# A change to a kernel

A Trainium2 kernel in raw Bass. Each change is traced through the code before it is run; then its result is given, and at the end why.

## The inputs

From the reference program:

~~~python
D_MODEL = 1024
BATCH = 1
SEQ = 256
DEPTH = 2
CHUNK = 64
D_PLE = 256
N_EVEN = (DEPTH + 1) // 2
N_ODD = DEPTH // 2
D_FF = 2816
A_HEADS = 8
A_KV_HEADS = 2
A_GROUP = A_HEADS // A_KV_HEADS
A_HEAD_DIM = 64
A_WIDTH = A_HEADS * A_HEAD_DIM
A_KV_WIDTH = A_KV_HEADS * A_HEAD_DIM
A_WINDOW = 128
A_PREV_CHUNKS = A_WINDOW // CHUNK
B_WIDTH = 512
B_BLOCKS = 8
B_BLOCK = B_WIDTH // B_BLOCKS
B_CONV = 4
RG_C = 8.0
AB_PROJ = A_WIDTH + 2 * A_KV_WIDTH + 2 * B_WIDTH
C_HEADS = 8
C_HEAD_DIM = 128
C_WIDTH = C_HEADS * C_HEAD_DIM
C_CONV = 4
C_PROJ = 4 * C_WIDTH + 2 * C_HEADS
DN_ALPHA = (2.0 * DEPTH) ** 0.25
DN_BETA = (8.0 * DEPTH) ** -0.25
LN_EPS = 1e-5
NORM_EPS = 1e-6
NEG = -1e30
GRID_W = 64
CTX_LEN = 256
HEAD_DIM = 64
A_GROUP_2 = A_HEADS // A_KV_HEADS
B_HEADS = 8
NA_ROWS = 8
NA_COLS = 16
Q_BLOCK = 128
ROPE_THETA = 10000.0
MLA_HEADS = 16
MLA_Q_LORA = 768
MLA_KV_LORA = 256
MLA_NOPE_DIM = 64
MLA_ROPE_DIM = 32
MLA_V_DIM = 64
CONV_WIDTH = 3
N_MOD = 6
EPS = 1e-6
def setup_inputs(seed=0):
    out = dict(first_inputs(seed))
    for name, value in second_inputs(seed + 1).items():
        if name != "x":
            out[name + "_2"] = value
    return out
def setup_inputs(seed=0):
    import zlib
    import numpy as np
    out = dict(_drawn_inputs(seed))
    spreads = {}
    factors = {'ple_bg': 8.0,
     'a_sinks': 8.0,
     'b_conv_b': 5.25,
     'b_ba': 8.0,
     'b_bx': 8.0,
     'c_norm_g': 8.0,
     'ctx_2': 5.83,
     'l0_q_gain_2': 8.0,
     'l0_k_gain_2': 8.0,
     'l0_rpb_2': 27.446,
     'l0_ln1_b_2': 2.795,
     'l0_conv_b_2': 8.0,
     'l0_ln2_b_2': 2.795,
     'l1_cq_gain_2': 8.0,
     'l1_ckv_gain_2': 8.0,
     'l1_w_uq_2': 5.629,
     'l1_ln1_b_2': 2.929,
     'l1_conv_b_2': 36.611,
     'l1_ln2_b_2': 2.867}
    for name, (base, spread) in spreads.items():
        noise = np.random.default_rng([zlib.crc32(name.encode()), seed]).standard_normal(out[name].shape)
        drawn = base * np.exp(spread * noise) if base else spread * noise
        out[name] = jnp.asarray(drawn.astype(out[name].dtype))
    for name, factor in factors.items():
        out[name] = (out[name] * factor).astype(out[name].dtype)
    return out
~~~

## The kernel

This version passes the check below. Parts that the changes do not touch are left out, as marked.

~~~python
from contextlib import ExitStack
import numpy as np
import concourse.bass as bass
from concourse import mybir
F32 = mybir.dt.float32
F32R = mybir.dt.float32r
ACT = mybir.ActivationFunctionType
ALU = mybir.AluOpType
AX = mybir.AxisListType
P = 128
D = 1024
KC = D // P
T = 256
F = 2816
NT = F // P
# ... lines 16 to 18 left out
ALPHA = 4.0 ** 0.25
# ... lines 20 to 71 left out
FFNS = ["ffn1_0", "ffn2_0", "ffn1_1", "ffn2_1", "l0", "l1"]
# ... lines 73 to 170 left out
LNS = ["ffn1_0", "ab", "ffn2_0", "ffn1_1", "c", "ffn2_1", "l0_1x", "l0_1c", "l0_2x", "l0_2c", "l1_1", "l1_2"]
Z0 = {"ffn1_0": 0, "ab": 8, "ffn2_0": 16, "ffn1_1": 24, "c": 32, "ffn2_1": 40, "l0_1x": 48, "l0_1c": 56, "l0_2": 64,
# ... lines 173 to 180 stand in the diff
ZIN = {k: i + 1 for i, k in enumerate(["ffn1_0", "ab", "ffn2_0", "ffn1_1", "c", "ffn2_1", "even", "l0_x", "l0_c",
                                       "odd", "l1"])}
XSPLITS = ["ffn1_0", "ab", "ab2", "ffn2_0", "ple0", "ffn1_1", "c", "c2", "ffn2_1", "ple1", "l0_x", "l0_c", "l1"]
ATT = [("ab", 8), ("e", 32), ("f", 16), ("m", 32)]
ATT0 = {"ab": 0, "e": 4, "f": 20, "m": 28}
class Steps:
    def __init__(self, sem, names):
        self.sem, self.names, self.done = sem, list(names), 0
# ... lines 189 to 192 left out
    def at(self, name):
        return self.sem, self.names.index(name) + 1
    def end(self):
        return self.sem, len(self.names)
def build_program(nc, wstream, params, consts, xin, cin, pin, wab, out):
    with ExitStack() as top:
        pe, act, dve, pool, sp = nc.tensor, nc.scalar, nc.vector, nc.gpsimd, nc.sync
        sem = lambda name: top.enter_context(nc.semaphore(name))
        place = [-(-nc.sbuf_base // 32) * 32]
        def put(name, shape, dtype=F32, over=None):
            size = 4 * int(np.prod(shape))
            if over is None:
                at = place[0]
                place[0] += -(-size // 32) * 32
                assert place[0] <= nc.sbuf_usable_end, (name, place[0], nc.sbuf_usable_end)
            else:
                base, off = over
                at, room = spots[base]
                assert off + size <= room, (name, off, size, room)
                at += off
            spots[name] = (at, size)
            return nc.alloc_sbuf_tensor_at(name, [P] + list(shape), dtype, offset=at)
        spots = {}
        ring = put("ring", [RING, SLOT])
        XH = put("XH", [8192])
        X, H = put("X", [2, KC, T], over=("XH", 0)), put("H", [2, KC, T], over=("XH", 16384))
        xc = put("xc", [2, KC, 2, T], F32R, ("XH", 0))
        xc_whole = put("xc_whole", [2, KC, 2, T], over=("XH", 0))
        Z = put("Z", [2, KC, T])
# ... lines 222 to 224 left out
        xs = put("xs", [KC, 2, T], F32R, ("big", 49152))
# ... lines 226 to 232 left out
        MOD = put("MOD", [2, 48, 2])
        rstd = put("rstd", [2 * T])
        lnv = put("lnv", [2 * T])
        hsc = put("hsc", [3, 4, T])
        hT, sg, cg = (put(n, [4, T], over=("hsc", 4096 * i)) for i, n in enumerate(("hT", "sg", "cg")))
        cond = put("cond", [KC, 16, 2])
        ada_stage = put("ada_stage", [4, 2 * P])
# ... lines 240 to 246 stand in the diff
        free = put("free", [3296])
# ... lines 248 to 250 left out
        def pcol(name, i=0, n=1):
            return PV[:, PCOL[name] + i:PCOL[name] + i + n]
        ident, mean, ones = const("ident"), const("mean"), const("ones")
        flat = lambda buf, k: buf[:, 2 * k:2 * k + 2, :].rearrange("p a n -> p (a n)")
        row = lambda b: ps[:, b, 0:T]
        four = lambda b: ps[:, b, :].rearrange("p (u n) -> p u n", u=4)
        in_params, in_x, in_consts, in_p, in_ctx, in_wab, out_done = (
            sem(n) for n in ("in_params", "in_x", "in_consts", "in_p", "in_ctx", "in_wab", "out_done"))
# ... lines 259 to 264 left out
        x_high, x_low = sem("x_high_done"), sem("x_low_done")
# ... lines 266 to 268 left out
        z_scaled, z_done, x_done = sem("z_scaled"), sem("z_done"), sem("x_done")
        mean_done, centred, squared, var_done = (sem(n) for n in ("mean_done", "centred", "squared", "var_done"))
# ... lines 271 to 276 stand in the diff
        scored, maxed, exped, normed = (sem("att_" + n) for n in ("scored", "maxed", "exped", "normed"))
# ... lines 278 to 303 left out
        def act_high(i):
            act.wait_ge(*loaded(TILES[i][0]))
            if PREV[i] is not None:
                name, value = TAKEN[PREV[i]]
                act.wait_ge(signal[name], value)
            act.activation(parts_of(i)[0], tile_of(i), ACT.Copy).then_inc(high_part, 1)
        def dve_low(i):
            hi, lo = parts_of(i)
            dve.wait_ge(high_part, i + 1)
            dve.tensor_tensor(lo, tile_of(i), hi.bitcast(F32), ALU.subtract).then_inc(low_part, 1)
        def act_xhigh(src):
            for c in range(0, KC, 2):
                act.activation(xs[:, c:c + 2, 0, :], src[:, c:c + 2, :], ACT.Copy).then_inc(x_high, 1)
# ... lines 317 to 323 left out
        def x_split(name):
            return x_low, 4 * (XSPLITS.index(name) + 1)
# ... lines 326 to 347 left out
        def x_parts(name):
            return 4 * XSPLITS.index(name)
# ... lines 350 to 408 left out
        def ln_half(name):
            return LN_HALF.get(name, 0)
        def ln_banks(name):
            return LN_BANKS.get(name, (4, 5))
        def ln_scratch(name):
            if LNS.index(name) < 6:
                return H[:, 1, 0:4, :], H[:, 0, :, :]
            return ln_sum[:, :, :], ln_sq[:, :, :]
        def ln_cols(name, c):
            n, j = LN_COLS.index(name[0:4]), ln_half(name)
            return (ln_col[:, n, k, c, j:j + 1] for k in range(2))
        def x_target(name, part, c):
            if name in ("l0_1x", "l0_1c"):
                return xc[:, ln_half(name), c, part, :]
            return xs[:, c, part, :]
        def x_whole(name, c):
            if name in ("l0_1x", "l0_1c"):
                return xc_whole[:, ln_half(name), c, 1, :]
            return xs_whole[:, c, 1, :]
        def pe_mean(name):
            for q in range(4):
                pe.wait_ge(z_paired, 4 * LNS.index(name) + q + 1)
                mm = pe.matmul(row(ln_banks(name)[0]), mean, ln_scratch(name)[0][:, q, :], start=(q == 0), stop=(q == 3))
# ... lines 432 to 448 stand in the diff
            dve.tensor_tensor(ln_scratch(name)[0][:, q, :], Z[:, j, 2 * q, :], Z[:, j, 2 * q + 1, :],
                              ALU.add).then_inc(z_paired, 1)
        def z_pair(name, q):
            return Z[:, ln_half(name), 2 * q:2 * q + 2, :]
        def spread(a):
            return a.unsqueeze(1).broadcast_to([P, 2, T])
        def dve_centre(name, q):
            if q == 0:
                dve.wait_ge(mean_done, LNS.index(name) + 1)
            z = z_pair(name, q)
            dve.tensor_tensor(z, z, spread(row(ln_banks(name)[0])), ALU.subtract).then_inc(centred, 1)
# ... lines 460 to 485 stand in the diff
            dve.wait_ge(low_whole, 8 * k + 2 * q + 2)
# ... lines 487 to 493 stand in the diff
                dve_centre(name, q)
            for q in range(4):
# ... lines 496 to 549 stand in the diff
                act.wait_ge(*x_split(X_AFTER[name]))
                act.wait_ge(x_high, x_parts(X_AFTER[name]) + 4)
            else:
                act.wait_ge(h_made, KC)
            for c in range(c0, c1):
                z = act.activation(Z[:, j, c, :], Z[:, j, c, :], ACT.Identity, scale=ln_res[:, n, 0, c:c + 1],
                                   bias=ln_res[:, n, 1, c:c + 1])
            if c1 == KC:
                z.then_inc(z_scaled, 1)
        def dve_ln_columns():
            for n, (g, b, layer, part) in enumerate((("l0_ln1g", "l0_ln1b", 0, 3), ("l0_ln2g", "l0_ln2b", 1, 0),
                                                     ("l1_ln1g", "l1_ln1b", 1, 3))):
                shift = MOD[:, layer, 8 * part:8 * part + 8, :]
                scale = MOD[:, layer, 8 * part + 8:8 * part + 16, :]
# ... lines 564 to 570 left out
        def pe_ffn(f, name):
# ... lines 572 to 584 left out
            def gate_up_first():
                pe.wait_ge(low_part, i0 + 2)
                for c in range(KC):
                    if c % 2 == 0:
                        pe.wait_ge(x_low, x_parts(name) + c // 2 + 1)
# ... lines 590 to 610 left out
        def act_ffn(f, name, src, conv=None, ahead=0, copies=0):
# ... lines 612 to 616 left out
            def hidden(t):
# ... lines 618 to 621 left out
                else:
                    v = NT * (f - 4) + t
                    act.activation(cg[:, k, :], gate, ACT.Identity, scale=pcol(f"l{conv}_cw", NT + t),
                                   bias=pcol(f"l{conv}_cb", t)).then_inc(conv_mid, 1)
# ... lines 626 to 630 left out
            for i in range(ahead, 5):
                act_high(i0 + i)
            hidden(0)
            if name == "l1":
# ... lines 635 to 642 stand in the diff
                    act_high(i0 + 3 * t + 3)
                    act_high(i0 + 3 * t + 4)
# ... lines 645 to 647 left out
        def dve_ffn(f, name, src, coef, conv=None, ahead=0):
# ... lines 649 to 651 left out
            def hidden(t):
# ... lines 653 to 665 left out
                dve.tensor_tensor(hl[:, t % 2, :], hT[:, k, :], hh[:, t % 2, :].bitcast(F32),
                                  ALU.subtract).then_inc(hidden_low, 1)
# ... lines 668 to 678 left out
            dve.wait_ge(z_scaled, ZIN[name])
# ... lines 680 to 754 left out
        def dve_attention(A, beside=()):
# ... lines 756 to 787 left out
        def act_attention(A, beside=()):
            n, G, base = A["n"], A["G"], ATT0[A["name"]]
            K = 1024 // G
            for i in range(n + 3):
# ... lines 792 to 799 left out
                if i < n:
# ... lines 801 to 806 left out
                    for m in range(G):
                        e = act.activation(A["pb"][i % 3][:, m * K:(m + 1) * K],
                                           ps[:, banks[m // per], (m % per) * K:(m % per + 1) * K], ACT.Exp,
                                           bias=nm[:, m:m + 1], accum_out=den[:, m:m + 1])
# ... lines 811 to 832 left out
        def ab_scores(i, banks):
# ... lines 834 to 837 left out
            bias = slot(n).rearrange("p (h g k) -> p h g k", g=2, k=T)
# ... lines 839 to 854 left out
        def pe_mixer_ab():
# ... lines 856 to 862 left out
            pe_two_tiles(t0, 0, 1, x_parts("ab"))
# ... lines 864 to 866 left out
            for t in range(3, 12):
# ... lines 868 to 870 left out
                if t == 10:
                    pe.wait_ge(in_wab, 16)
                    pe.wait_ge(ada_copied, ada["mm"] // KC)
                    pe.wait_ge(*lru_v.at("conv"))
# ... lines 875 to 880 stand in the diff
            pe.wait_ge(ab_out_a, 7)
# ... lines 882 to 884 left out
            for c in range(KC):
                i = TILE0["ab_out"] + c
                pe.wait_ge(x_low, 4 * XSPLITS.index("ab2") + c // 2 + 1)
                pe.wait_ge(low_part, i + 1)
                for o in range(KC):
                    y, w = ps[:, o // 2, (o % 2) * T:(o % 2 + 1) * T], BUF[i]
                    pe.matmul(y, wh[:, w, o, :], xs[:, c, 0, :], start=(c == 0 and o % 2 == 0), stop=False,
                              skip_group_check=True)
                    pe.matmul(y, wl[:, w, o, :], xs[:, c, 0, :], start=False, stop=False, skip_group_check=True)
                    mm = pe.matmul(y, wh[:, w, o, :], xs[:, c, 1, :], start=False, stop=(c == KC - 1),
                                   skip_group_check=True)
# ... lines 896 to 904 stand in the diff
                    act_high(t0 + t + 2)
# ... lines 906 to 909 left out
                if t == 9:
                    act.wait_ge(ab_out_v, 8)
                    act.activation(ab_y[:, 4:8, :], ab_bg[:, :, :], ACT.Square).then_inc(*lru_a("square"))
                if t >= 8:
                    act.wait_ge(*tile_done(t0 + t))
                    act.activation(ab_q[:, t - 8, :], row(t % 4), ACT.Copy, scale=0.125).then_inc(ab_out_a, 1)
                if t == 10:
                    act.wait_ge(*lru_v.at("cubic"))
                    act.activation(ab_y[:, 4:8, :], ab_y[:, 4:8, :], ACT.Tanh,
                                   scale=float(np.sqrt(2 / np.pi))).then_inc(*lru_a("tanh"))
                    for k in range(8):
                        act.wait_ge(lru_p, 2 * (k // 2) + 2)
                        dst, hb = ((ab_tr, ab_hba), (ab_ti, ab_hbx))[k // 4]
                        act.activation(dst[:, k % 4, :], ps[:, 4 + k // 2, (k % 2) * T:(k % 2 + 1) * T], ACT.Tanh,
                                       bias=hb[:, k % 4:k % 4 + 1], scale=0.5).then_inc(*lru_a(("gate", k)))
            act.wait_ge(*raw_tile("ab_in", 0))
            act.activation(ab_k[:, :], row(0), ACT.Copy).then_inc(ab_out_a, 1)
            for tt in range(2):
                act.wait_ge(*raw_tile("ab_in", 1 + tt))
# ... lines 929 to 933 left out
            def recurrence_root():
                act.wait_ge(*lru_v.at("neg"))
                act.activation(ab_la[:, :, :], ab_m1[:, :, :], ACT.Sqrt, scale=-1.0).then_inc(*lru_a("root"))
# ... lines 937 to 939 left out
            for q in range(4):
# ... lines 941 to 945 left out
                act.activation(xs[:, c, 0, :], ab_y[:, c, :], ACT.Copy).then_inc(x_high, 1)
# ... lines 947 to 951 left out
        def dve_mixer_ab():
            t0 = TILE0["ab_in"]
            def gate_columns():
                dve.tensor_scalar(ab_nsink, pcol("sink", 0, 8), -1.0, None, ALU.mult).then_inc(*lru_v("nsink"))
# ... lines 956 to 959 left out
            def convolve(t):
                xt = ab_xb[:, t, :]
                vdone(dve.tensor_scalar(xt, ab_bx[:, t, 0:T], pcol("b_cw", t), pcol("b_cb", t), ALU.mult, ALU.add))
                for tap in range(1, 4):
# ... lines 964 to 967 left out
                    elif t == 3:
# ... lines 969 to 972 left out
            z, bg = ab_y[:, 4:8, :], ab_bg[:, :, :]
# ... lines 974 to 979 stand in the diff
                    dve.wait_ge(*tile_done(t0 + t))
                    dst = ab_bx[:, t, 3:T + 3] if t < 4 else ab_bg[:, t - 4, :]
                    dve.tensor_copy(dst, row(t % 4)).then_inc(ab_out_v, 1)
# ... lines 983 to 1032 left out
            for c in range(KC):
                zc = Z[:, 0, c, :]
                dve.tensor_tensor(zc, zc, ps[:, c // 2, (c % 2) * T:(c % 2 + 1) * T], ALU.add).then_inc(z_done, 1)
                if c % 2:
                    dve_pair("ab", c // 2)
        def dve_add_branch(section, name, t, coef, half=0):
            if t == 0:
                dve.wait_ge(z_scaled, ZIN[{"l0_1x": "even", "l0_1c": "even", "l1_1": "odd"}.get(name, name)])
# ... lines 1041 to 1045 left out
            dve.scalar_tensor_tensor(z, row(t % 4), coef, z, ALU.mult, ALU.add).then_inc(z_done, 1)
# ... lines 1047 to 1060 left out
        def act_ple_proj(i, part):
            for k in (2 * part, 2 * part + 1):
                act.wait_ge(*raw_tile(f"ple_p_{i}", 2 * k + 1))
                act.activation(flat(ple_pp, k), ps[:, (6, 7, 0, 1)[k], :], ACT.Copy).then_inc(ple_proj, 1)
        def pe_ple(i):
# ... lines 1066 to 1072 left out
                if t % 2:
                    pe_ada(8)
# ... lines 1075 to 1080 stand in the diff
            act.wait_ge(ple_bias, i + 1)
            for t in range(8):
                act.wait_ge(*tile_done(t0 + t))
                act.activation(ple_th[:, t, :], row(PLE_BANK[t % 4]), ACT.Tanh, scale=0.5,
                               bias=ple_hb[:, i, t:t + 1]).then_inc(ple_gate, 1)
# ... lines 1086 to 1089 left out
        def dve_ple(i):
            t0 = TILE0[f"ple_g_{i}"]
# ... lines 1092 to 1097 stand in the diff
                dve.wait_ge(ple_gate, 8 * i + t + 1)
                dve.scalar_tensor_tensor(ple_th[:, t, :], ple_th[:, t, :], 1.0, ple_pp[:, t, :], ALU.add,
                                         ALU.mult).then_inc(ple_sum, 1)
                dve.wait_ge(ple_sum, 8 * i + t + 1)
                dve.scalar_tensor_tensor(X[:, 0, t, :], ple_th[:, t, :], 0.5, X[:, 0, t, :], ALU.mult,
                                         ALU.add).then_inc(x_ple, 1)
        c_q, c_k, c_v = (put(n, [8, T], over=(b, 8192)) for n, b in (("c_q", "X"), ("c_k", "Z"), ("c_v", "H")))
# ... lines 1105 to 1133 left out
        c_gate_v = Steps(sem("c_gate_vector"), ["eps", "b", "a", "neg", "sp", "g", "E", "eDm0", "eDm1", "gl", "b2", "left",
# ... lines 1135 to 1602 left out
        def dve_mixer_c():
# ... lines 1604 to 1632 left out
            def new_values(c):
                r, g = RS[c % 2], c // 2
                for q in G2:
# ... lines 1636 to 1638 left out
                    dve.tensor_tensor(V[r, QS[q], g, :], V[r, QS[q], g, :],
                                      ps[r, 5 + 2 * q, :].rearrange("p (h n) -> p h n", n=P),
                                      ALU.subtract).then_inc(*c_scan_v(("v", c, q)))
# ... lines 1642 to 1665 left out
            def gated_o(k):
                pair = flat(c_o, k)
                dve.scalar_tensor_tensor(pair, pair, pcol("c_ng"), flat(c_z, k), ALU.mult,
                                         ALU.mult).then_inc(*c_o_v(f"z{k}"))
            def o_low(k):
                dve.wait_ge(x_high, 4 * XSPLITS.index("c2") + k + 1)
                c = slice(2 * k, 2 * k + 2)
# ... lines 1673 to 1678 stand in the diff
            gates = ps[:, 4, 0:32].rearrange("p (a k) -> p a k", a=2)
            dve.wait_ge(*raw_tile("c_g", 0))
            dve.tensor_scalar(halves_of(g_u[:, 0:16]), gates[:, :, 0:8], -1.0, None, ALU.mult).then_inc(*c_gate_v("b"))
            dve.tensor_tensor(halves_of(g_u[:, 16:32]), gates[:, :, 8:16],
                              pcol("c_dt", 0, 8).unsqueeze(1).broadcast_to([P, 2, 8]), ALU.add).then_inc(*c_gate_v("a"))
# ... lines 1684 to 2129 left out
        F0, G0 = TILE0["l0"], NT * FFNS.index("l0")
# ... lines 2131 to 2198 left out
        def act_both_ffn():
# ... lines 2200 to 2218 left out
            def hidden(t, ahead=()):
                k, n = t % 2, G0 + t
                act.wait_ge(gate_up_done, n + 1)
                act.activation(fcg[:, k, :, :], ps[:, 4 + 2 * k, :].rearrange("p (j n) -> p j n", j=2), ACT.Identity,
                               scale=pcol("l0_cw", NT + t), bias=pcol("l0_cb", t)).then_inc(conv_mid, 1)
# ... lines 2224 to 2259 left out
            for m in range(1, 2 * NPAIR):
# ... lines 2261 to 2264 left out
                if k in (1, 2):
                    act_square("l0_2x", 2 * k - 2)
                    act_square("l0_2x", 2 * k - 1)
# ... lines 2268 to 2271 left out
                    act_modulated("l0_2x", 2 * (k - 6) + 1)
# ... lines 2273 to 2279 stand in the diff
            y = ps[:, o, j * T:(j + 1) * T] if o < 4 else ps[:, 4 + 2 * j + (o - 4) // 2, (o % 2) * T:(o % 2 + 1) * T]
            z = Z[:, j, o, :]
            dve.scalar_tensor_tensor(z, y, MOD[:, 0, 40 + o, j:j + 1], z, ALU.mult, ALU.add).then_inc(z_done, 1)
        def dve_both_ffn():
            def branch(j, t):
                name = ("l0_1x", "l0_1c")[j]
# ... lines 2286 to 2304 left out
            dve_scaled("l0_1x", 2)
            dve_modulated_low("l0_1x", 1)
            branch(1, 4)
            dve_scaled("l0_1x", 3)
            dve_modulated_low("l0_1x", 2)
            branch(1, 5)
# ... lines 2311 to 2317 stand in the diff
                dve.wait_ge(conv_mid, t + 1)
                dve.scalar_tensor_tensor(fcg[:, k, :, 1:T], gate[:, :, 0:T - 1], pcol("l0_cw", t), fcg[:, k, :, 1:T],
                                         ALU.mult, ALU.add).then_inc(conv_side, 1)
                dve.wait_ge(conv_side, 2 * t + 1)
                dve.scalar_tensor_tensor(fcg[:, k, :, 0:T - 1], gate[:, :, 1:T], pcol("l0_cw", 2 * NT + t),
# ... lines 2323 to 2329 left out
                dve.tensor_tensor(fl[:, k, :, :], buf[:, at, :, :], fh[:, k, :, :].bitcast(F32),
                                  ALU.subtract).then_inc(hidden_low, 1)
            def last_low(m):
# ... lines 2333 to 2335 left out
                dve.tensor_tensor(fl[:, m % 2, :, :], buf[:, at:at + 2, j, :], fh[:, m % 2, :, :].bitcast(F32),
                                  ALU.subtract).then_inc(f_low, 1)
# ... lines 2338 to 2491 left out
        def act_odd_mixer():
            R_IN = RAW0["l1_in"]
            def rsqrt(i, N):
                act.wait_ge(*m_v_.at(f"eps{i}"))
                act.activation(m_rq[:, i, 0:N], m_rq[:, i, 0:N], ACT.Ln).then_inc(*m_a(f"ln{i}"))
                act.wait_ge(*m_a.at(f"ln{i}"))
                act.activation(m_rq[:, i, 0:N], m_rq[:, i, 0:N], ACT.Exp, scale=-0.5).then_inc(*m_a(f"rs{i}"))
            for t in range(6):
                act.wait_ge(raw_done, R_IN + t + 1)
                act.activation(m_cq_sq[:, t, :], row(t % 4), ACT.Square)
                act.activation(m_cq[:, t, :], row(t % 4), ACT.Copy).then_inc(*m_a(f"cq{t}"))
# ... lines 2503 to 2515 left out
            for t in range(8):
                act.wait_ge(*raw_tile("l1_uq", t))
                act.activation(m_q[0:NOPE, 2 * t, :], ps[0:64, t % 4, 0:T], ACT.Copy,
                               scale=m_scale).then_inc(*m_a(f"qn{t}"))
            for t in range(4):
                act.wait_ge(*raw_tile("l1_uq", 8 + t))
                act.activation(m_qr[:, t, :], row(t % 4), ACT.Copy, scale=m_scale).then_inc(*m_a(f"qr{t}"))
# ... lines 2523 to 2531 left out
        def dve_odd_mixer():
# ... lines 2533 to 2539 stand in the diff
                dve.wait_ge(*m_p.at(f"sum{i}"))
                dve.tensor_scalar(m_rq[:, i, 0:N], ps[:, 4 + i, 0:N], 1.0 / (n * P), 1e-6, ALU.mult,
                                  ALU.add).then_inc(*m_v_(f"eps{i}"))
                dve.wait_ge(*m_a.at(f"rs{i}"))
                for c in range(n):
                    s = dve.scalar_tensor_tensor(dst[:, c, :], dst[:, c, :], pcol(gain, c), m_rq[:, i, 0:N], ALU.mult,
# ... lines 2546 to 2577 left out
        def tiles(section):
            return TILE0[section], TILE0[section] + 1
        def pe_program():
            pe_ada(40)
            pe.wait_ge(in_x, 16)
            pe.wait_ge(in_consts, 16)
            pe.wait_ge(in_p, 16)
            fill = (lambda: pe_ada(12),) * 2
# ... lines 2586 to 2600 left out
        def act_program():
# ... lines 2602 to 2604 left out
            act.wait_ge(in_params, 16)
            act.activation(cond[:, :, :, :], pcol("cond", 0, 16).rearrange("p (c j) -> p c j", j=2).unsqueeze(2)
                           .broadcast_to([P, KC, 16, 2]), ACT.Silu).then_inc(cond_ready, 1)
# ... lines 2608 to 2629 stand in the diff
            act.dma_start(X[:, 1, :, :], cin).then_inc(in_ctx, 16)
            act_even_mixer()
            act_both_ffn()
            act_odd_mixer()
# ... lines 2634 to 2676 stand in the diff
            pool_ada()
        def sp_program():
            for n, r in enumerate(LOADS):
# ... lines 2680 to 2684 left out
            sp.wait_ge(*x_normed("l1_2"))
            sp.dma_start(out, X[:, 0, :, :]).then_inc(out_done, 16)
# ... lines 2687 to 2740 left out
    def put(name, a):
        n = dict(CONSTS)[name]
        c[:, CCOL[name]:CCOL[name] + n] = a[:, 0:n]
# ... lines 2744 to 2785 left out
    for name, at in (("c_q", 0), ("c_k", D), ("c_v", 2 * D), ("c_z", 3 * D)):
# ... lines 2787 to 2801 left out
    def put(name, a):
        a = np.asarray(a).reshape(-1, P).T
        pv[:, PCOL[name]:PCOL[name] + a.shape[1]] = a
# ... lines 2805 to 2849 left out
~~~

## The check

Each version is built for the chip and then run in the instruction-level simulator with its race detector on. The run must end, and the outputs must be finite and agree with the reference within bounds. A version can fail by a data race, a semaphore race, a deadlock, NaN or inf, wrong values, a read of memory that it has not written, or a refusal by the build. The simulator fills memory that was never written with NaN and refuses most reads of bytes that still belong to an earlier tile.

## Change 1, to the kernel above

~~~diff
--- before.py
+++ after.py
@@ -173,8 +173,13 @@
       "l1_1": 80, "l1_2": 88}
 LN_HALF = {"l0_1c": 1, "l0_2c": 1}
 LN_BANKS = {"l0_1c": (0, 1), "l0_2x": (0, 1)}
+LN_LATE = LNS[6:]
+MOMENTS = LNS[0:6] + LNS[10:12]
+CENTRED = LNS[6:10]
+LN_GB = {name: (f"ln_g{k // 3}{k % 3}", f"ln_b{k // 3}{k % 3}") for k, name in enumerate(LNS[0:6])}
 LN_COLS = ["l0_1", "l0_2", "l1_1"]
-X_MADE = ["ffn1_0", "ab", "ffn2_0", "ffn1_1", "c", "ffn2_1", "l1_2"]
+X_MADE = ["ffn1_0", "ffn2_0", "ffn1_1", "ffn2_1", "l1_2"]
+LN_AB = {"ffn2_0": ("ab", 2), "ffn2_1": ("c", 10)}
 X_AFTER = {"ffn1_0": "ab", "ab": "ffn2_0", "ffn2_0": "ple0", "ffn1_1": "c", "c": "ffn2_1", "ffn2_1": "ple1",
            "l0_1x": "l0_x", "l0_1c": "l0_c", "l1_1": "l1"}
 FFN_LN = {"ffn1_0": "ffn1_0", "ffn2_0": "ffn2_0", "ffn1_1": "ffn1_1", "ffn2_1": "ffn2_1", "l1": "l1_2"}
@@ -240,7 +245,7 @@
         ada_rows = [put("ada_rows0", [2 * P])] + [put(f"ada_rows{q + 1}", [2 * P], over=(b, 1024))
                                                  for q, b in enumerate(("rstd", "lnv"))]
         att_small = put("att_small", [3, 16])
-        ln_eps = put("ln_eps", [2])
+        ln_eps = put("ln_eps", [18])
         ln_sum, ln_sq = put("ln_sum", [4, T], over=("hsc", 0)), put("ln_sq", [KC, T], over=("hsc", 4096))
         ln_col = put("ln_col", [3, 2, KC, 2], over=("cond", 0))
         ln_res = put("ln_res", [3, 2, KC], over=("cond", 512))
@@ -271,6 +276,8 @@
         ln_done, rstd_done, z_normed, eps_set = (sem(n) for n in ("ln_done", "rstd_done", "z_normed", "eps_set"))
         z_paired, squares_paired, down_bank = sem("z_paired"), sem("squares_paired"), sem("down_bank_done")
         ln_cols_made, h_made, low_whole = sem("ln_columns_made"), sem("h_made"), sem("low_whole")
+        two_squares, square_of_mean, var_ready, less_mean, z_gained = (
+            sem(n) for n in ("two_squares_summed", "square_of_mean", "variance_ready", "less_mean", "z_gained"))
         ple_proj, ple_gate, x_ple, ple_bias = (sem(n) for n in ("ple_proj", "ple_gate", "x_ple", "ple_bias"))
         mod_ready, mod_rows = sem("mod_ready"), sem("mod_transposed")
         cond_ready = sem("cond_ready")
@@ -432,17 +439,29 @@
             mm.then_inc(mean_done, 1)
         def pe_variance(name):
             for q in range(4):
-                pe.wait_ge(squares_paired, 4 * LNS.index(name) + q + 1)
+                pe.wait_ge(squares_paired, 4 * CENTRED.index(name) + q + 1)
                 mm = pe.matmul(row(ln_banks(name)[1]), mean, ln_scratch(name)[1][:, 2 * q, :], start=(q == 0),
                                stop=(q == 3))
             mm.then_inc(var_done, 1)
+        def pe_moments(name):
+            i, (sums, sq) = LNS.index(name), ln_scratch(name)
+            for q in range(4):
+                pe.wait_ge(z_paired, 4 * i + q + 1)
+                mm = pe.matmul(row(4), mean, sums[:, q, :], start=(q == 0), stop=(q == 3))
+                if q < 2:
+                    pe.wait_ge(squared, 4 * i + q + 1)
+                    for c in (2 * q, 2 * q + 1):
+                        pe.matmul(row(5), mean, sq[:, c, :], start=(c == 0), stop=False)
+            mm.then_inc(mean_done, 1)
+            for q in (2, 3):
+                pe.wait_ge(two_squares, 2 * MOMENTS.index(name) + q - 1)
+                mm = pe.matmul(row(5), mean, sq[:, 2 * q, :], start=False, stop=(q == 3))
+            mm.then_inc(var_done, 1)
         def pe_layer_norm(name, fill=(None, None)):
-            pe_mean(name)
-            if fill[0]:
-                fill[0]()
-            pe_variance(name)
-            if fill[1]:
-                fill[1]()
+            pe_moments(name)
+            for work in fill:
+                if work:
+                    work()
         def dve_pair(name, q, count=None):
             j = ln_half(name)
             dve.wait_ge(z_done, Z0[name] + 2 * q + 2 if count is None else count)
@@ -460,26 +479,43 @@
         def dve_square_pair(name, q):
             sq = ln_scratch(name)[1]
             dve.wait_ge(squared, 4 * LNS.index(name) + q + 1)
-            dve.tensor_tensor(sq[:, 2 * q, :], sq[:, 2 * q, :], sq[:, 2 * q + 1, :], ALU.add).then_inc(squares_paired, 1)
+            dve.tensor_tensor(sq[:, 2 * q, :], sq[:, 2 * q, :], sq[:, 2 * q + 1, :], ALU.add
+                              ).then_inc(squares_paired if name in CENTRED else two_squares, 1)
         def dve_scaled(name, q):
             if q == 0:
                 dve.wait_ge(rstd_done, LNS.index(name) + 1)
+            if name in MOMENTS:
+                dve.wait_ge(less_mean, 4 * MOMENTS.index(name) + q + 1)
             z = z_pair(name, q)
             dve.tensor_tensor(z, z, spread(rstd[:, 0:T]), ALU.mult).then_inc(z_normed, 1)
-        def dve_x_and_low(name, q, affine):
+        def dve_less_mean(name, q):
+            dve.wait_ge(squared, 4 * LNS.index(name) + q + 1)
+            z = z_pair(name, q)
+            dve.tensor_tensor(z, z, spread(row(4)), ALU.subtract).then_inc(less_mean, 1)
+        def dve_gained(name, q):
+            if q == 0:
+                dve.wait_ge(rstd_done, LNS.index(name) + 1)
+            dve.wait_ge(less_mean, 4 * MOMENTS.index(name) + q + 1)
             for c in (2 * q, 2 * q + 1):
-                dve.wait_ge(z_normed, 4 * LNS.index(name) + q + 1)
-                dve.tensor_scalar(X[:, 0, c, :], Z[:, 0, c, :], pcol(affine[0], c), pcol(affine[1], c), ALU.mult,
-                                  ALU.add).then_inc(x_done, 1)
+                z = Z[:, 0, c, :]
+                dve.scalar_tensor_tensor(z, z, pcol(LN_GB[name][0], c), rstd[:, 0:T], ALU.mult,
+                                         ALU.mult).then_inc(z_gained, 1)
+        def dve_low_of_gained(name, q):
             dve.wait_ge(x_high, x_parts(X_AFTER[name]) + q + 1)
-            dve.wait_ge(x_done, 8 * X_MADE.index(name) + 2 * q + 2)
-            c = slice(2 * q, 2 * q + 2)
-            dve.tensor_tensor(xs[:, c, 1, :], X[:, 0, c, :], xs[:, c, 0, :].bitcast(F32), ALU.subtract).then_inc(x_low, 1)
+            dve.wait_ge(z_gained, 8 * LNS.index(name) + 2 * q + 2)
+            for c in (2 * q, 2 * q + 1):
+                low = dve.scalar_tensor_tensor(xs[:, c, 1, :], Z[:, 0, c, :], pcol(LN_GB[name][1], c),
+                                               xs[:, c, 0, :].bitcast(F32), ALU.add, ALU.subtract)
+            low.then_inc(x_low, 1)
+        def dve_x(name):
+            dve.wait_ge(z_gained, 8 * LNS.index(name) + 8)
+            for c in range(KC):
+                dve.tensor_scalar(X[:, 0, c, :], Z[:, 0, c, :], pcol(LN_GB[name][1], c), None, ALU.add).then_inc(x_done, 1)
         def dve_modulated_low(name, q):
             k = x_parts(X_AFTER[name]) // 4 - XSPLITS.index("l0_x")
             for c in (2 * q, 2 * q + 1):
                 g, b = ln_cols(name, c)
-                dve.wait_ge(z_normed, 4 * LNS.index(name) + q + 1)
+                dve.wait_ge(z_normed, 4 * LN_LATE.index(name) + q + 1)
                 dve.tensor_scalar(x_whole(name, c), Z[:, ln_half(name), c, :], g, b, ALU.mult,
                                   ALU.add).then_inc(low_whole, 1)
             dve.wait_ge(x_high, x_parts(X_AFTER[name]) + q + 1)
@@ -487,7 +523,7 @@
             c = slice(2 * q, 2 * q + 2)
             dve.tensor_tensor(x_target(name, 1, c), x_whole(name, c), x_target(name, 0, c).bitcast(F32),
                               ALU.subtract).then_inc(x_low, 1)
-        def dve_layer_norm(name, affine=None, ahead=()):
+        def dve_layer_norm(name, ahead=()):
             for t in ahead[0:1]:
                 dve_low(t)
             for q in range(4):
@@ -496,54 +532,108 @@
                 dve_square_pair(name, q)
             for t in ahead[1:2]:
                 dve_low(t)
-            def finish(q):
-                if affine is not None:
-                    dve_x_and_low(name, q, affine)
-                elif name in X_AFTER:
-                    dve_modulated_low(name, q)
             dve_scaled(name, 0)
             dve_scaled(name, 1)
-            finish(0)
+            if name in X_AFTER:
+                dve_modulated_low(name, 0)
             dve_scaled(name, 2)
-            finish(1)
+            if name in X_AFTER:
+                dve_modulated_low(name, 1)
             dve_scaled(name, 3)
-            finish(2)
-            finish(3)
+            if name in X_AFTER:
+                dve_modulated_low(name, 2)
+                dve_modulated_low(name, 3)
+        def dve_moments(name, ahead=()):
+            i = MOMENTS.index(name)
+            for t in ahead[0:1]:
+                dve_low(t)
+            dve_square_pair(name, 2)
+            dve_square_pair(name, 3)
+            for t in ahead[1:2]:
+                dve_low(t)
+            dve.wait_ge(square_of_mean, i + 1)
+            dve_less_mean(name, 0)
+            dve.wait_ge(var_done, LNS.index(name) + 1)
+            dve.tensor_tensor(lnv[:, 0:T], row(5), rstd[:, 0:T], ALU.subtract).then_inc(var_ready, 1)
+            dve_less_mean(name, 1)
+            dve_less_mean(name, 2)
+        def dve_norm_to_parts(name, ahead=()):
+            dve_moments(name, ahead)
+            dve_gained(name, 0)
+            dve_less_mean(name, 3)
+            dve_low_of_gained(name, 0)
+            dve_gained(name, 1)
+            dve_gained(name, 2)
+            dve_low_of_gained(name, 1)
+            dve_gained(name, 3)
+            dve_low_of_gained(name, 2)
+            dve_low_of_gained(name, 3)
+        def dve_norm_to_modulated(name, ahead=()):
+            dve_moments(name, ahead)
+            dve_scaled(name, 0)
+            dve_less_mean(name, 3)
+            dve_modulated_low(name, 0)
+            dve_scaled(name, 1)
+            dve_scaled(name, 2)
+            dve_modulated_low(name, 1)
+            dve_scaled(name, 3)
+            dve_modulated_low(name, 2)
+            dve_modulated_low(name, 3)
         def act_square(name, q):
-            act.wait_ge(centred, 4 * LNS.index(name) + q + 1)
+            if name in CENTRED:
+                act.wait_ge(centred, 4 * CENTRED.index(name) + q + 1)
+            else:
+                act.wait_ge(z_done, Z0[name] + 2 * q + 2)
             act.activation(ln_scratch(name)[1][:, 2 * q:2 * q + 2, :], z_pair(name, q), ACT.Square).then_inc(squared, 1)
         def act_factor(name):
             i, eps = LNS.index(name), int(LNS.index(name) >= 6)
-            act.wait_ge(var_done, i + 1)
-            act.activation(lnv[:, 0:T], row(ln_banks(name)[1]), ACT.Ln, bias=ln_eps[:, eps:eps + 1]).then_inc(ln_done, 1)
+            if name in CENTRED:
+                act.wait_ge(var_done, i + 1)
+                act.activation(lnv[:, 0:T], row(ln_banks(name)[1]), ACT.Ln, bias=ln_eps[:, eps:eps + 1]).then_inc(ln_done, 1)
+            else:
+                act.wait_ge(var_ready, MOMENTS.index(name) + 1)
+                act.activation(lnv[:, 0:T], lnv[:, 0:T], ACT.Ln, bias=ln_eps[:, eps:eps + 1]).then_inc(ln_done, 1)
             act.wait_ge(ln_done, i + 1)
             act.activation(rstd[:, 0:T], lnv[:, 0:T], ACT.Exp, scale=-0.5).then_inc(rstd_done, 1)
-        def act_x_high(name, c, affine=None):
-            g, b = ln_cols(name, c) if affine is None else (pcol(affine[0], c), pcol(affine[1], c))
-            act.wait_ge(z_normed, 4 * LNS.index(name) + c // 2 + 1)
-            h = act.activation(x_target(name, 0, c), Z[:, ln_half(name), c, :], ACT.Identity, scale=g, bias=b)
+        def act_x_high(name, c):
+            if name in LN_GB:
+                act.wait_ge(z_gained, 8 * LNS.index(name) + c + 1)
+                h = act.activation(xs[:, c, 0, :], Z[:, 0, c, :], ACT.Identity, bias=pcol(LN_GB[name][1], c))
+            else:
+                g, b = ln_cols(name, c)
+                act.wait_ge(z_normed, 4 * LN_LATE.index(name) + c // 2 + 1)
+                h = act.activation(x_target(name, 0, c), Z[:, ln_half(name), c, :], ACT.Identity, scale=g, bias=b)
             if c % 2:
                 h.then_inc(x_high, 1)
-        def act_layer_norm(name, affine=None, ada_mms=0, ahead=(), beside=None):
+        def act_layer_norm(name, ada_mms=0, ahead=()):
+            act.preload_act_table_set("natural_log_exp_and_others")
             for t in ahead[0:1]:
                 act_high(t)
-            for q in range(4):
-                act_square(name, q)
-            act.preload_act_table_set("natural_log_exp_and_others")
-            if beside:
-                beside()
+            act_moments(name)
             for t in ahead[1:2]:
                 act_high(t)
             act_factor(name)
             for c in range(KC):
-                act_x_high(name, c, affine)
+                act_x_high(name, c)
             act_ada(ada_mms)
+        def act_moments(name):
+            for q in range(4):
+                act_square(name, q)
+            act.wait_ge(mean_done, LNS.index(name) + 1)
+            act.activation(rstd[:, 0:T], row(4), ACT.Square).then_inc(square_of_mean, 1)
         def x_normed(name):
             return x_done, 8 * (X_MADE.index(name) + 1)
         def act_scale(name, halves=slice(0, 1)):
             if name in X_AFTER.values():
                 act.wait_ge(x_high, x_parts(name) + 4)
             act.activation(Z[:, halves, :, :], X[:, halves, :, :], ACT.Copy, scale=ALPHA).then_inc(z_scaled, 1)
+        def act_residual_of_gained(name):
+            act.wait_ge(*x_split(name))
+            act.wait_ge(x_high, x_parts(name) + 4)
+            at = LN_AB[name][1]
+            for c in range(KC):
+                z = act.activation(Z[:, 0, c, :], Z[:, 0, c, :], ACT.Identity, scale=ALPHA, bias=ln_eps[:, at + c:at + c + 1])
+            z.then_inc(z_scaled, 1)
         def act_residual(name, c0=0, c1=KC):
             n, j = LN_COLS.index(name[0:4]), ln_half(name)
             if name in X_AFTER:
@@ -635,8 +725,9 @@
                 act_residual("l1_1")
             else:
                 if src is None:
-                    act.wait_ge(*x_normed({"ffn2_0": "ab", "ffn2_1": "c"}[name]))
-                act_scale(name)
+                    act_residual_of_gained(name)
+                else:
+                    act_scale(name)
             act_high(i0 + 5)
             for t in range(1, NT):
                 if t + 1 < NT:
@@ -875,6 +966,7 @@
                     for k in range(8):
                         pe.matmul(ps[:, 4 + k // 2, (k % 2) * T:(k % 2 + 1) * T], ab_w[:, k, :], ab_xb[:, k % 4, :],
                                   start=True, stop=True, skip_group_check=True).then_inc(lru_p, 1)
+            pe.wait_ge(*x_normed("ffn1_0"))
             pe_raw_tiles("ab_in", 6, 1, KC, lambda c: X[:, 0, c, :], T, lambda t: bank(12))
             w = slot(AT["ab_in", 6]).rearrange("p (c m) -> p c m", c=KC)
             pe_tokens(w[:, :, P:2 * P], KC, lambda c, tt: X[:, 0, c, tt * P:(tt + 1) * P], 2, P, lambda tt: bank(13 + tt))
@@ -896,9 +988,9 @@
                 mm.then_inc(proj_done, 1)
         def act_mixer_ab():
             t0 = TILE0["ab_in"]
+            act_high(t0 + 2)
             act.wait_ge(*x_normed("ffn1_0"))
             act.dma_start(ab_w[:, :, :], wab).then_inc(in_wab, 16)
-            act_high(t0 + 2)
             act_scale("ab")
             for t in range(12):
                 if 1 <= t and t + 2 < 12:
@@ -974,6 +1066,8 @@
             for t in range(12):
                 if t + 2 < 12:
                     dve_low(t0 + t + 2)
+                if t == 0:
+                    dve_x("ffn1_0")
                 if t == 1:
                     gate_columns()
                 if t < 8:
@@ -1075,6 +1169,7 @@
             pe_ada(8)
         def act_ple(i, after):
             t0 = TILE0[f"ple_g_{i}"]
+            act_ple_proj(i, 0)
             act_ple_proj(i, 1)
             for t in range(2, 4):
                 act_high(t0 + t)
@@ -1092,6 +1187,8 @@
             dve.tensor_scalar(ple_hb[:, i, :], pcol(f"ple_b{i}", 0, 8), 0.5, None, ALU.mult).then_inc(ple_bias, 1)
             for t in range(2, 4):
                 dve_low(t0 + t)
+            dve_x(f"ffn2_{i}")
+            dve.wait_ge(*x_normed(f"ffn2_{i}"))
             for t in range(8):
                 if t + 4 < 8:
                     dve_low(t0 + t + 4)
@@ -1673,6 +1770,7 @@
                 dve.tensor_tensor(xs[:, c, 1, :], c_o[:, c, :], xs[:, c, 0, :].bitcast(F32), ALU.subtract).then_inc(x_low, 1)
             dve.memset(c_eps[:, 0:1], 1e-6)
             dve.memset(c_eps[:, 1:2], P * 1e-12).then_inc(*c_gate_v("eps"))
+            dve_x("ffn1_1")
             dve_low(t0 + 2)
             convolve(0)
             dve_low(t0 + 3)
@@ -2273,7 +2371,7 @@
             act_residual("l0_2x")
         def act_modulated(name, c):
             g, b = ln_cols(name, c)
-            act.wait_ge(z_normed, 4 * LNS.index(name) + c // 2 + 1)
+            act.wait_ge(z_normed, 4 * LN_LATE.index(name) + c // 2 + 1)
             act.activation(H[:, ln_half(name), c, :], Z[:, ln_half(name), c, :], ACT.Identity, scale=g,
                            bias=b).then_inc(h_made, 1)
         def dve_last_branch(j, o):
@@ -2311,7 +2409,7 @@
             dve_modulated_low("l0_1x", 3)
             branch(1, 6)
             branch(1, 7)
-            dve_layer_norm("l0_1c", None, (F0 + 2, F0 + 3))
+            dve_layer_norm("l0_1c", (F0 + 2, F0 + 3))
             def hidden(t, ahead=()):
                 k, n = t % 2, G0 + t
                 gate, up = (ps[:, 4 + 2 * k + u, :].rearrange("p (j n) -> p j n", j=2) for u in range(2))
@@ -2533,7 +2631,7 @@
             dve_layer_norm("l0_2c")
             for c in range(KC):
                 g, b = ln_cols("l0_2c", c)
-                dve.wait_ge(z_normed, 4 * LNS.index("l0_2c") + c // 2 + 1)
+                dve.wait_ge(z_normed, 4 * LN_LATE.index("l0_2c") + c // 2 + 1)
                 dve.tensor_scalar(H[:, 1, c, :], Z[:, 1, c, :], g, b, ALU.mult, ALU.add).then_inc(h_made, 1)
             for i, (name, dst, N, n, gain) in enumerate((("cq", m_cq, T, 6, "cq_gain"),
                                                          ("ckv", m_ckv, 2 * T, 2, "ckv_gain"))):
@@ -2608,22 +2706,20 @@
             act_ada(40)
             act.wait_ge(in_x, 16)
             act_ffn(0, "ffn1_0", X[:, 0])
-            act.wait_ge(eps_set, 1)
-            act_layer_norm("ffn1_0", ("ln_g00", "ln_b00"), 64, ahead=tiles("ab_in"))
+            act.wait_ge(eps_set, 3)
+            act_layer_norm("ffn1_0", 64, ahead=tiles("ab_in"))
             act_mixer_ab()
-            act_layer_norm("ab", ("ln_g01", "ln_b01"), 128, ahead=tiles("ffn2_0"))
+            act_layer_norm("ab", 128, ahead=tiles("ffn2_0"))
             act_ffn(1, "ffn2_0", None, ahead=2)
-            act_layer_norm("ffn2_0", ("ln_g02", "ln_b02"), ahead=tiles("ple_g_0"),
-                           beside=lambda: act_ple_proj(0, 0))
+            act_layer_norm("ffn2_0", ahead=tiles("ple_g_0"))
             act_ple(0, "ffn2_0")
             act.wait_ge(x_ple, 8)
             act_ffn(2, "ffn1_1", X[:, 0], copies=168)
-            act_layer_norm("ffn1_1", ("ln_g10", "ln_b10"), 192, ahead=tiles("c_k"))
+            act_layer_norm("ffn1_1", 192, ahead=tiles("c_k"))
             act_mixer_c()
-            act_layer_norm("c", ("ln_g11", "ln_b11"), 344, ahead=tiles("ffn2_1"))
+            act_layer_norm("c", 344, ahead=tiles("ffn2_1"))
             act_ffn(3, "ffn2_1", None, ahead=2)
-            act_layer_norm("ffn2_1", ("ln_g12", "ln_b12"), ahead=tiles("ple_g_1"),
-                           beside=lambda: act_ple_proj(1, 0))
+            act_layer_norm("ffn2_1", ahead=tiles("ple_g_1"))
             act_ple(1, "ffn2_1")
             act_ada(384)
             act.wait_ge(ple_sum, 16)
@@ -2634,43 +2730,49 @@
             act.wait_ge(valued, ATT0["m"] + 16)
             act_layer_norm("l1_1", ahead=tiles("l1"))
             act_ffn(5, "l1", None, conv=1, ahead=2)
-            for q in range(4):
-                act_square("l1_2", q)
             act.preload_act_table_set("natural_log_exp_and_others")
+            act_moments("l1_2")
             act_factor("l1_2")
             for c in range(0, KC, 2):
-                act.wait_ge(z_normed, 4 * LNS.index("l1_2") + c // 2 + 1)
+                act.wait_ge(z_normed, 4 * LN_LATE.index("l1_2") + c // 2 + 1)
                 act.activation(X[:, 0, c, :], Z[:, 0, c, :], ACT.Identity, scale=pcol("l1_ln2g", c),
                                bias=pcol("l1_ln2b", c)).then_inc(x_done, 1)
         def dve_program():
             dve.memset(ln_eps[:, 0:1], 1e-5)
             dve.memset(ln_eps[:, 1:2], 1e-6).then_inc(eps_set, 1)
-            for s in (in_params, in_x, in_consts):
+            dve.wait_ge(in_params, 16)
+            for k, (name, at) in enumerate(LN_AB.values()):
+                dve.tensor_scalar(ln_eps[:, at:at + KC], pcol(LN_GB[name][1], 0, KC), ALPHA, None, ALU.mult
+                                  ).then_inc(eps_set, 1)
+            for s in (in_x, in_consts):
                 dve.wait_ge(s, 16)
             half = lambda c: 0.5
             dve_ffn(0, "ffn1_0", X[:, 0], half)
-            dve_layer_norm("ffn1_0", ("ln_g00", "ln_b00"), tiles("ab_in"))
+            dve_norm_to_parts("ffn1_0", tiles("ab_in"))
             dve_mixer_ab()
-            dve_layer_norm("ab", ("ln_g01", "ln_b01"), tiles("ffn2_0"))
+            dve_norm_to_parts("ab", tiles("ffn2_0"))
             dve_ffn(1, "ffn2_0", None, half, ahead=2)
-            dve_layer_norm("ffn2_0", ("ln_g02", "ln_b02"), tiles("ple_g_0"))
+            dve_norm_to_parts("ffn2_0", tiles("ple_g_0"))
             dve_ple(0)
             dve_ffn(2, "ffn1_1", X[:, 0], half)
-            dve_layer_norm("ffn1_1", ("ln_g10", "ln_b10"), tiles("c_k"))
+            dve_norm_to_parts("ffn1_1", tiles("c_k"))
             dve_mixer_c()
-            dve_layer_norm("c", ("ln_g11", "ln_b11"), tiles("ffn2_1"))
+            dve_norm_to_parts("c", tiles("ffn2_1"))
             dve_ffn(3, "ffn2_1", None, half, ahead=2)
-            dve_layer_norm("ffn2_1", ("ln_g12", "ln_b12"), tiles("ple_g_1"))
+            dve_norm_to_parts("ffn2_1", tiles("ple_g_1"))
             dve_ple(1)
             dve_adaln()
             dve_even_mixer()
             dve_both_ffn()
             dve_odd_mixer()
-            dve_layer_norm("l1_1", None, tiles("l1"))
+            dve_norm_to_modulated("l1_1", tiles("l1"))
             dve_ffn(5, "l1", None, lambda c: MOD[:, 1, 40 + c, 0:1], conv=1, ahead=2)
-            dve_layer_norm("l1_2")
+            dve_moments("l1_2")
+            dve_less_mean("l1_2", 3)
+            for q in range(4):
+                dve_scaled("l1_2", q)
             for c in range(1, KC, 2):
-                dve.wait_ge(z_normed, 4 * LNS.index("l1_2") + c // 2 + 1)
+                dve.wait_ge(z_normed, 4 * LN_LATE.index("l1_2") + c // 2 + 1)
                 dve.tensor_scalar(X[:, 0, c, :], Z[:, 0, c, :], pcol("l1_ln2g", c), pcol("l1_ln2b", c), ALU.mult,
                                   ALU.add).then_inc(x_done, 1)
         def pool_program():
~~~

### Trace

1. The diff, in order.
- Name lists LN_LATE, MOMENTS, CENTRED, LN_GB and LN_AB are added; X_MADE drops "ab" and "c".
- `ln_eps` grows from 2 to 18 floats. Five semaphores are added.
- `pe_variance` is renumbered. `pe_moments` writes banks 4 and 5, and `pe_layer_norm` calls it and then runs the fills.
- New DVE helpers: `dve_less_mean`, `dve_gained`, `dve_low_of_gained`, `dve_x`, `dve_moments`, `dve_norm_to_parts`, `dve_norm_to_modulated`.
- `act_square`, `act_factor` and `act_x_high` branch on the name. `act_moments` and `act_residual_of_gained` are new.
- Mixers: X of ffn1_0, ffn1_1 and ffn2_i is written later, and PE gains a wait before the raw `ab_in` tile.
- `act_ple_proj(i, 0)` moves after the norm. Main programs call the new helpers, and `eps_set` is awaited at 3.

2. Numbering. LNS has 12 names. MOMENTS gives ffn1_0=0 to ffn2_1=5, l1_1=6, l1_2=7. CENTRED gives l0_1x=0 to l0_2c=3. LN_LATE gives l0_1x=0 to l1_2=5. `z_normed` is now incremented only by `dve_scaled`, four per late name: l1_2 waits 4*5+q+1 = 21..24, after five names gave 20. `squared`, `mean_done`, `var_done` and `rstd_done` still rise for all names and keep LNS.index. `centred` and `squares_paired` rise for CENTRED only, with matching waits. These agree.

3. `two_squares`: DVE adds two per MOMENTS name (pairs 2 and 3), and PE waits 2i+q-1. For ffn1_0 that is 1 and 2; for ffn1_1 (i=3) 7 and 8; for l1_2 15 and 16. `less_mean`: l1_2 reaches 32, and `dve_scaled` q=3 waits 4*7+4 = 32. `z_gained`: ffn2_1 reaches 48, and its waits end at 8*5+8 = 48. All agree.

4. `x_done`: `dve_x` runs for ffn1_0, ffn2_0, ffn1_1 and ffn2_1, eight each, in X_MADE order, and l1_2 adds eight to 40. `sp` waits x_normed("l1_2") = 40. This closes.

5. Could the new matmuls disturb each other's accumulation? Row(4) starts at q=0 in bank 4, row(5) at c=0 in bank 5. As the Trainium skill's PSUM page says, a first matmul clears written bits only in its own bank, so interleaving the groups is sound. Row(5) sums sq chunks 0..3 singly, then paired 4 and 6: eight chunks in all. `mm` for `mean_done` is the q=3 row(4) matmul, since the inner matmuls do not assign it.

6. Bank collisions. ACT squares row(4) after `mean_done`; DVE reads row(4) only after `square_of_mean`. DVE reads row(5) after `var_done`. Does `dve_less_mean(name, 3)`, now late, meet a later PE write to bank 4? It precedes `dve_low_of_gained(name, 0)` on DVE, and the next section's split matmuls wait on x_low. For l1_1 it precedes `dve_modulated_low(name, 0)` likewise. Only the fills run earlier. Their full bank list is in left-out lines, but the ple projections are read from (6,7,0,1).

7. rstd and lnv reuse. ACT puts mean² in rstd, and DVE reads it into lnv before `var_ready`. ACT takes Ln in place, waits `ln_done`, then overwrites rstd. DVE uses it after `rstd_done`. The earlier norm's readers of rstd finish before the next z_paired, hence before mean_done. The single PSUM input of the DVE subtract is legal, and so is each `dve_less_mean`.

8. Squares are now written as soon as z_done allows. Does the scratch still hold live data? For the first six it is H[:, 0]; the previous norm's PE reads ended at var_done, which ACT saw through var_ready. For l1_2 it is hsc 4096..12287, that is sg and cg. z_done for a pair follows the last hidden tile's down matmul, after the hidden values were read. For l1_1 ACT waits `valued` first. Z is changed by `dve_less_mean` only after `squared` for that pair.

9. Deadlock over ahead tiles. ACT: act_high(ahead0), four squares, wait mean_done, act_high(ahead1). DVE: dve_low(ahead0), pairs 2 and 3, dve_low(ahead1), wait square_of_mean. PE needs z_paired, squared 1 and 2, then two_squares; each precedes the ahead1 wait on its engine. If ahead0 depended on something released in fill[0], a cycle would exist, since fill[0] formerly followed only the mean. PREV and the ring releases are in left-out lines; nothing printed makes that link.

10. Mixer ab. ACT issues `act_high(t0 + 2)` before waiting x_normed. DVE does `dve_low(t0 + 2)` at t=0, then `dve_x`. So neither blocks the other. ACT then writes Z through `act_scale("ab")` after x_done 8, which follows the DVE low reads and dve_x on the same engine. PE waits for X before the raw tile. In mixer c, dve_x precedes dve_low(t0+2), so a PE read of X after the third tile is ordered. The PE lines there are left out.

11. ffn2_0 and ffn2_1 residual: `act_residual_of_gained` waits for all four lows and highs, then computes ALPHA*Z + ALPHA*b. Columns 2..9 hold ln_b01 and 10..17 hold ln_b11; LN_GB["ab"] has k=1 and LN_GB["c"] k=4, so these are right. `eps_set` 3 = 1+1+1. Writes end at column 17 of 18. X is stale during these FFNs, but the printed calls pass src None.

12. Values. High is z·g·r + b rounded, and low is the same sum minus high, so the parts add to X. `dve_x` writes the same sum, and dve_ple waits x_normed before adding. Variance as E[z²]-mean² in fp32 loses little unless the mean dwarfs the spread; the inputs suggest no such case. Epsilon indices are unchanged.

13. PLE: the ACT evacuation of banks 6 and 7 now follows the norm. PE's fills no longer precede var_done, so ACT reaches it without needing them. The table preload moved before Square; a pass of the back end places needed loads, per the Trainium skill's ScalarE page.

14. Users of `pe_layer_norm` and `act_layer_norm` for l0 names would break, yet none is printed, and the CENTRED branches keep the direct helpers for them. `ln_eps` adds 64 bytes. The riskiest new access is the late row(4) read by `dve_less_mean(name, 3)`; `dve_low_of_gained(name, 0)` behind it on DVE and the x_low wait close it. The forecast is a pass, with the remaining risk in left-out waits.

Verdict before the run: it passes the check (chance of passing: 72 in 100).

### Result

The version passed the check. It also gave the right result on a Trainium2 chip.

## Why change 1 passed

A near version deadlocked:

~~~text
DeadlockException: Deadlock detected!
simulate(): machine quiescent with 52 timeline(s) still parked — deadlock:
  core 0 I-16912: parked on SemWait { wait: SyncWait { sync_type: semaphore, id: 134, ant_name: Some("x_done"), wait_mode: sem_ge_imm, wait_value: Some(8), wait_reg: None }, receive_overhead_ns: 4 }
  core 0 I-1992: parked on SemWait { wait: SyncWait { sync_type: semaphore, id: 117, ant_name: Some("low_part_done"), wait_mode: sem_ge_imm, wait_value: Some(69), wait_reg: None }, receive_overhead_ns: 29 }
~~~

From that version to this one:

~~~diff
--- before.py
+++ after.py
@@ -989,7 +989,7 @@
         def act_mixer_ab():
             t0 = TILE0["ab_in"]
+            act_high(t0 + 2)
             act.wait_ge(*x_normed("ffn1_0"))
             act.dma_start(ab_w[:, :, :], wab).then_inc(in_wab, 16)
-            act_high(t0 + 2)
             act_scale("ab")
             for t in range(12):
~~~

The easiest place to break is the start of the ab mixer. The change moves the writes of X for `"ffn1_0"` out of the norm and into `dve_x("ffn1_0")`, which DVE issues at `t == 0`, after `dve_low(t0 + t + 2)`. That call first runs `dve.wait_ge(high_part, i + 1)` for tile t0 + 2, and only ACT's `act_high(t0 + 2)` supplies that increment. In this version it stands ahead of `act.wait_ge(*x_normed("ffn1_0"))`, so DVE gets through and raises `x_done` to 8.

In the near version ACT waits for `x_done` at 8 first. DVE then holds at the low part of the same tile and never reaches `dve_x`: a cycle of two engines. The message fits. One instruction is parked on `x_done` 8, likely ACT's. Another is parked on `low_part_done` 69, likely PE's. The feed-forward block takes 3 * 22 = 66 tiles, so t0 is likely 66, and 69 is the count for tile 68 = t0 + 2.

The deciding rule comes from the code: the increment that a wait needs must not stand, on its own engine, behind something that waits for what the waiter does only after that wait. The message shows the outcome when it does.

The trace in hindsight. The forecast was right. Step 10 decided it: it places `act_high(t0 + 2)` before the wait for `x_normed`, and `dve_low(t0 + 2)` before `dve_x`, and concludes that "neither blocks the other". That is the place where the near version stopped. Step 14 names another access as the riskiest, the late read of row(4), which it closes by DVE order and `x_low`. Steps 6, 9 and 10 rested partly on left-out lines: the banks of the fills, `PREV` and the ring releases, and PE's part of mixer c. Step 12 guessed that the mean does not dwarf the spread. The pass and the right result on the chip settle these for this schedule and these inputs only.

To carry over. When a change moves the write of a buffer later on one engine, list every wait that engine meets before the new place. Check that the increments for those waits are issued ahead of the other engines' waits on the moved write.
